# A change to a kernel

A Trainium2 kernel in Tile. Each change is traced through the code before it is run; then its result is given, and at the end why.

## The inputs

From the reference program:

~~~python
D_MODEL = 1024
BATCH = 1
SEQ = 512
DEPTH = 1
PLE_DIM = 256
CONV_WIDTH = 1024
CONV_K = 3
N_HEADS = 4
QK_DIM = 1024
V_DIM = 2048
DK = QK_DIM // N_HEADS
DV = V_DIM // N_HEADS
CHUNK = 64
EPS = 1e-6
SPLIT_SIZES = (CONV_WIDTH, CONV_WIDTH, CONV_WIDTH, CONV_WIDTH,
               QK_DIM, QK_DIM, V_DIM, V_DIM, V_DIM, N_HEADS, N_HEADS,
               D_MODEL, D_MODEL)
N_IN = sum(SPLIT_SIZES)
SPLIT_POINTS = tuple(int(s) for s in np.cumsum(SPLIT_SIZES)[:-1])
kernel_name = "hybrid_shortconv_mlstm_gated_merge"
_drawn_inputs = setup_inputs
def setup_inputs(seed: int = 0) -> dict:
    key = jax.random.key(seed)
    ks = jax.random.split(key, 16)
    nrm = jax.random.normal
    f32 = jnp.float32
    x = nrm(ks[0], (BATCH, SEQ, D_MODEL), f32)
    p = nrm(ks[1], (DEPTH, BATCH, SEQ, PLE_DIM), f32)
    g_mix = 1.0 + 0.02 * nrm(ks[2], (DEPTH, D_MODEL), f32)
    w_in = nrm(ks[3], (DEPTH, D_MODEL, N_IN), f32) * D_MODEL ** -0.5
    conv_w = nrm(ks[4], (DEPTH, CONV_K, CONV_WIDTH), f32) * CONV_K ** -0.5
    conv_b = 0.02 * nrm(ks[5], (DEPTH, CONV_WIDTH), f32)
    w_a_out = nrm(ks[6], (DEPTH, CONV_WIDTH, D_MODEL), f32) * CONV_WIDTH ** -0.5
    gb_noise = 0.1 * nrm(ks[7], (DEPTH, 2 * N_HEADS), f32)
    f_offset = jnp.concatenate([jnp.zeros((N_HEADS,), f32), jnp.linspace(3.0, 6.0, N_HEADS, dtype=f32)])
    b_gates = gb_noise + f_offset
    g_head = 1.0 + 0.02 * nrm(ks[8], (DEPTH, V_DIM), f32)
    w_b_out = nrm(ks[9], (DEPTH, V_DIM, D_MODEL), f32) * V_DIM ** -0.5
    w_o = nrm(ks[10], (DEPTH, D_MODEL, D_MODEL), f32) * D_MODEL ** -0.5
    g_ple = 1.0 + 0.02 * nrm(ks[11], (DEPTH, D_MODEL), f32)
    w_ple_gate = nrm(ks[12], (DEPTH, D_MODEL, D_MODEL), f32) * D_MODEL ** -0.5
    w_ple = nrm(ks[13], (DEPTH, PLE_DIM, D_MODEL), f32) * PLE_DIM ** -0.5
    g_final = 1.0 + 0.02 * nrm(ks[14], (D_MODEL,), f32)
    return {"x": x, "p": p, "g_mix": g_mix, "w_in": w_in, "conv_w": conv_w,
            "conv_b": conv_b, "w_a_out": w_a_out, "b_gates": b_gates,
            "g_head": g_head, "w_b_out": w_b_out, "w_o": w_o, "g_ple": g_ple,
            "w_ple_gate": w_ple_gate, "w_ple": w_ple, "g_final": g_final}
def setup_inputs(seed=0):
    import zlib
    import numpy as np
    out = dict(_drawn_inputs(seed))
    spreads = {}
    factors = {'g_mix': 4.185,
     'conv_b': 44.696,
     'g_head': 64.0,
     'g_ple': 64.0,
     'g_final': 8.251,
     'p': 8.0,
     'w_ple_gate': 8.0,
     'w_ple': 8.0}
    for name, (base, spread) in spreads.items():
        noise = np.random.default_rng([zlib.crc32(name.encode()), seed]).standard_normal(out[name].shape)
        drawn = base * np.exp(spread * noise) if base else spread * noise
        out[name] = __import__('jax').numpy.asarray(drawn.astype(out[name].dtype))
    for name, factor in factors.items():
        out[name] = (out[name] * factor).astype(out[name].dtype)
    return out
~~~

## The kernel

This version passes the check below.

~~~python
from collections import deque
from contextlib import ExitStack
import concourse.bass as bass
import concourse.tile as tile
from concourse import mybir
from concourse.masks import make_identity
from concourse._compat import with_exitstack
F32 = mybir.dt.float32
F32R = mybir.dt.float32r
AF = mybir.ActivationFunctionType
ALU = mybir.AluOpType
P = 128
S = 512
NT = S // P
D = 1024
KT = D // P
PLE = 256
NH = 4
DK = 256
DV = 512
EPS = 1e-6
NEG = -1e30
XA, BA, CA, ZA = 0, 1024, 2048, 3072
Q, K, V, O, ZB = 4096, 5120, 6144, 8192, 10240
IG, GA, GB = 12288, 12296, 13320
HC = 4
HH = HC // 2
CW = 512
NRAW = 4
@with_exitstack
def hybrid_block(ctx, tc, x, p, g_mix, w_in, conv_w, conv_b, w_a_out, b_gates, g_head,
                 w_b_out, w_o, g_ple, w_ple_gate, w_ple, g_final, out):
    nc = tc.nc
    act, dve, pool, pe = nc.scalar, nc.vector, nc.gpsimd, nc.tensor
    ET = mybir.EngineType
    ctx.enter_context(tc.manual_schedule(engines={ET.PE, ET.Activation, ET.DVE, ET.Pool}))
    const = ctx.enter_context(tc.tile_pool(name="const", bufs=1))
    wraw = ctx.enter_context(tc.tile_pool(name="wraw", bufs=NRAW))
    wsplit = ctx.enter_context(tc.tile_pool(name="wsplit", bufs=2))
    ps_mm = ctx.enter_context(tc.tile_pool(name="ps_mm", bufs=4, space=bass.MemoryType.PSUM))
    ps_x = ctx.enter_context(tc.tile_pool(name="ps_x", bufs=4, space=bass.MemoryType.PSUM))
    dram = ctx.enter_context(tc.tile_pool(name="dram", bufs=1, space=bass.MemoryType.DRAM))
    def open_pool(name, bufs=1, **kw):
        c = tc.tile_pool(name=name, bufs=bufs, reuse_waits="tile", **kw)
        return c, c.__enter__()
    def close(*cs):
        for c in cs:
            c.__exit__(None, None, None)
    w_in_v = w_in[0].rearrange("(kt p) n -> p kt n", p=P)
    w_a_v = w_a_out[0].rearrange("(kt p) n -> p kt n", p=P)
    w_b_v = w_b_out[0].rearrange("(kt p) n -> p kt n", p=P)
    w_o_v = w_o[0].rearrange("(kt p) n -> p kt n", p=P)
    w_pg_v = w_ple_gate[0].rearrange("(kt p) n -> p kt n", p=P)
    w_ple_v = w_ple[0].rearrange("(kt p) n -> p kt n", p=P)
    chunks, operands = [], []
    H2 = S // 2
    def chunk(view, k0, pieces):
        got, pos = [], 0
        for c, n in pieces:
            got.append((view[:, k0:k0 + HC, c:c + n], slice(0, HC), slice(pos, pos + n)))
            pos += n
        chunks.append(got)
        return len(chunks) - 1
    def block(view, pieces, halves=(0, HC)):
        for k0 in halves:
            operands.append((chunk(view, k0, pieces), []))
    def pair(view, c1, c2):
        b11, b21, b12, b22 = (chunk(view, k, [(c, CW)]) for c, k in ((c1, 0), (c1, HC), (c2, 0), (c2, HC)))
        operands.extend([(b11, [(b11, b12)]), (b21, [(b12, b22)]), (b11, [(b11, b22)]), (b22, []), (b11, [(b11, b21)]),
                         (b12, []), (b11, [])])
    chunks.append([(w_ple_v[:, k:k + 1, n * CW:(n + 1) * CW], slice(2 * n + k, 2 * n + k + 1), slice(0, CW))
                   for n in range(2) for k in range(2)])
    operands.append((0, []))
    CONV = [[(o + c * P, P) for o in (XA, CA, BA, ZA)] for c in range(KT)]
    block(w_in_v, CONV[0])
    pair(w_in_v, GB, GB + CW)
    for h in range(NH):
        block(w_in_v, [(Q + h * DK, DK), (K + h * DK, DK)])
        pair(w_in_v, V + h * DV, O + h * DV)
        if h % 2 == 0:
            pair(w_in_v, ZB + h * DV, ZB + (h + 1) * DV)
    pair(w_in_v, GA, GA + CW)
    for n in range(2):
        block(w_b_v, [(n * CW, CW)], range(0, 16, HC))
    for c in range(1, KT):
        block(w_in_v, CONV[c])
    for view in (w_a_v, w_o_v, w_pg_v):
        for n in range(2):
            block(view, [(n * CW, CW)])
    last_use = {}
    for i, (r, add) in enumerate(operands):
        last_use[r] = i
        for to, _ in add:
            last_use[to] = i
    state = {"raw": 0, "split": 0, "use": 0}
    raws, splits, pieces, active = {}, {}, deque(), []
    def load_raw(between=None):
        i = state["raw"]
        state["raw"] += 1
        raws[i] = wraw.tile([P, HC, CW], F32, name=f"wraw{i}", tag="wraw")
        for src, ks, cs in chunks[i]:
            nc.sync.dma_start(raws[i][:, ks, cs], src)
            if between:
                between = between()
    def load_free():
        while state["raw"] < len(chunks) and len(raws) < NRAW:
            load_raw()
    def split_tiles(i, h):
        parts = [wsplit.tile([P, HH, CW], F32R, name=f"w{u}{i}{h}", tag=f"w{u}{h}", align_bytes=256)
                 for u in ("hi", "lo")]
        splits.setdefault(i, []).append(parts)
        return raws[operands[i][0]][:, HH * h:HH * h + HH, :], *parts
    def split_half(i, h, e_lo=None):
        t, hi, lo = split_tiles(i, h)
        act.activation(hi, t, AF.Copy)
        (e_lo or dve).tensor_tensor(lo, t, hi.bitcast(F32), ALU.subtract)
        ks = slice(HH * h, HH * h + HH)
        for to, c in operands[i][1]:
            nc.gpsimd.dma_start(raws[to][:, ks, :], chunks[c][0][0][:, ks, :], accum_op=ALU.add)
        if h == 1:
            done(i)
    def done(i):
        for c in [c for c in raws if last_use[c] == i]:
            del raws[c]
        load_free()
    def queue_split():
        i = state["split"]
        if i < len(operands):
            state["split"] = i + 1
            pieces.extend((i, h) for h in range(2))
    def next_operand():
        i = state["use"]
        state["use"] += 1
        while pieces:
            split_half(*pieces.popleft())
        queue_split()
        got = splits.pop(i)
        return [[got[kt // HH][u][:, kt % HH, :] for kt in range(HC)] for u in range(2)]
    def tick():
        if pieces:
            split_half(*pieces.popleft())
        for g in list(active):
            if next(g, True):
                active.remove(g)
    def step(task=None):
        tick()
        if task is not None:
            active.append(task)
    def drain():
        while active:
            tick()
    def tasks(*parts):
        for f in parts:
            if f:
                f()
            yield
    def mm3(ps, a, b, first, last, **kw):
        pe.matmul(ps, lhsT=a[0], rhs=b[0], start=first, stop=False, **kw)
        pe.matmul(ps, lhsT=a[0], rhs=b[1], start=False, stop=False, **kw)
        pe.matmul(ps, lhsT=a[1], rhs=b[0], start=False, stop=last, **kw)
    def cut(hi, lo, src, scale=None):
        if scale is None:
            act.activation(hi, src, AF.Copy)
            dve.tensor_tensor(lo, src, hi.bitcast(F32), ALU.subtract)
        else:
            act.activation(hi, src, AF.Copy, scale=scale)
            dve.scalar_tensor_tensor(lo, src, scale, hi.bitcast(F32), ALU.mult, ALU.subtract)
    def newton(e, a, r):
        dve.tensor_tensor(e, a, r, ALU.mult)
        dve.tensor_tensor(e, e, r, ALU.mult)
        dve.tensor_scalar(e, e, -0.5, 1.5, ALU.mult, ALU.add)
    ident = const.tile([P, P], F32, name="ident")
    make_identity(nc, ident)
    cmask = const.tile([P, P], F32, name="cmask")
    pool.memset(cmask, 0.0)
    pool.affine_select(out=cmask, in_=cmask, compare_op=ALU.is_ge, fill=NEG, base=0,
                       pattern=[[1, P]], channel_multiplier=-1)
    mhalf = const.tile([P, NT], F32, name="mhalf")
    pool.memset(mhalf, -0.5)
    ones = const.tile([P, 1], F32, name="ones")
    dve.memset(ones, 1.0)
    nmr = const.tile([64, S], F32R, name="nmr", align_bytes=256)
    pool.memset(nmr.bitcast(F32), 0.0)
    sel = const.tile([64, NH, P], F32R, name="sel", align_bytes=256)
    pool.memset(sel.bitcast(F32), 0.0)
    ple_d = dram.tile([P, NT, D], F32, name="ple_d")
    yt_d = [[dram.tile([P, 4, S], F32, name=f"yt_d{h}{u}") for u in range(2)] for h in range(NH - 1)]
    ya_d = [dram.tile([P, S], F32, name=f"ya_d{u}") for u in range(2)]
    sg_d = [dram.tile([P, NT, CW], F32, name=f"sg_d{g}") for g in range(4)]
    z_d = {h: dram.tile([P, NT, DV], F32, name=f"z_d{h}") for h in (1, 3)}
    m_d = [dram.tile([P, NT, CW], F32, name=f"m_d{n}") for n in range(2)]
    hn_ctx, hnp = open_pool("hn", side="right")
    hn_hi = hnp.tile([P, KT, S], F32R, name="hn_hi", align_bytes=256)
    hn_lo = hnp.tile([P, KT, S], F32R, name="hn_lo", align_bytes=256)
    hn = (hn_hi, hn_lo)
    hs_ctx, hsp = open_pool("hs", side="right")
    hs = [[hsp.tile([P, HC, H2], F32R, name=f"hs{i}{u}", align_bytes=256) for u in range(2)] for i in range(4)]
    tp_ctx, tp = open_pool("temps")
    def temp(tag, name=None, dt=F32):
        return tp.tile([P, S], dt, name=name or tag, tag=tag, bufs={"c": 3}.get(tag, 2))
    def bank(m):
        return ps_mm.tile([P, S], F32, name="mm", tag=("ma", "mb")[m // 2], bufs=2)
    def block_fm(post=None):
        pss = [None] * 4
        for c in range(2):
            w = next_operand()
            for m in range(4):
                if c == 0:
                    pss[m] = bank(m)
                for kt in range(HC):
                    mm3(pss[m], [u[kt][:, m * P:(m + 1) * P] for u in w], [u[:, c * HC + kt, :] for u in hn],
                        c == 0 and kt == 0, c == 1 and kt == HC - 1)
                step(post(m, pss[m]) if c == 1 else None)
    def block_tm(lhs, post):
        pss = [None] * NT
        for c, (parts, k0) in enumerate(lhs):
            w = next_operand()
            for t in range(NT):
                if c == 0:
                    pss[t] = bank(t)
                for kt in range(HC):
                    mm3(pss[t], [u[:, k0 + kt, t * P:(t + 1) * P] for u in parts], [u[kt] for u in w],
                        c == 0 and kt == 0, c == len(lhs) - 1 and kt == HC - 1)
                step(post(t, pss[t]) if c == len(lhs) - 1 else None)
    def strassen(lhs, sink):
        acc, bb, cc, sn, sv = ([None, None] for _ in range(5))
        def product(j, banks, tag, task):
            w = next_operand()
            for i in range(2):
                if tag:
                    banks[i] = ps_mm.tile([P, CW], F32, name="mm", tag=tag, bufs=2)
                for kt in range(HC):
                    mm3(banks[i], [u[:, kt, i * P:(i + 1) * P] for u in lhs[j]], [u[kt] for u in w],
                        bool(tag) and kt == 0, kt == HC - 1, skip_group_check=not tag)
                step(task(i))
        def snap(to, i, tag, src, scale):
            to[i] = temp(tag)
            act.activation(to[i], src, AF.Copy, scale=scale)
        def out(u, v, op):
            c = temp("c")
            dve.tensor_tensor(c, u, v, op)
            return c
        def t1(i):
            snap(sn, i, "s", acc[i], 1.0)
            yield
        def t2(i):
            yield from sink(0, i, out(sn[i], bb[i], ALU.add))
        def t3(i):
            snap(sv, i, "v", cc[i], 1.0)
            yield
        def t5(i):
            snap(sn, i, "s", acc[i], -1.0)
            yield from sink(1, i, out(sn[i], cc[i], ALU.subtract))
        def t6(i):
            snap(sn, i, "s", acc[i], -1.0)
            yield from sink(1, 2 + i, out(sn[i], sv[i], ALU.subtract))
        product(0, acc, "ma", t1)
        product(1, bb, "mb", t2)
        product(2, cc, "mb", t3)
        product(3, cc, None, lambda i: None)
        product(4, acc, None, t5)
        product(5, acc, None, t6)
        product(6, acc, None, lambda i: sink(0, 2 + i, acc[i]))
    def conv_tasks(c, put):
        w = [cw[:, j * KT + c:j * KT + c + 1] for j in range(3)]
        t = {}
        def xa(ps):
            t["x"] = temp("e", "cx")
            act.activation(t["x"], ps, AF.Copy)
            yield
        def ca(ps):
            u, v = temp("c", "cu"), temp("c", "cv")
            t["v"] = v
            dve.tensor_tensor(u, t["x"], ps, ALU.mult)
            dve.tensor_scalar(v, u, w[2], None, ALU.mult)
            for j in range(2):
                n = S - 2 + j
                dve.scalar_tensor_tensor(v[:, S - n:], u[:, :n], w[j], v[:, S - n:], ALU.mult, ALU.add)
            yield
        def ba(ps):
            dve.scalar_tensor_tensor(t["v"], t["v"], cb[:, c:c + 1], ps, ALU.add, ALU.mult)
            yield
        def za(ps):
            z = temp("e", "cz")
            act.activation(z, ps, AF.Sigmoid)
            dve.tensor_tensor(z, z, ps, ALU.mult)
            pool.tensor_tensor(t["v"], t["v"], z, ALU.mult)
            yield
            put(t["v"])
        return lambda m, ps: (xa, ca, ba, za)[m](ps)
    start_ctx, sp = open_pool("start")
    pin = sp.tile([P, NT, PLE], F32, name="pin", tag="hsf0", align_bytes=256)
    def load_p(k):
        nc.sync.dma_start(pin[:, :, k * P:(k + 1) * P],
                          p[0, 0, :, k * P:(k + 1) * P].rearrange("(t p) c -> p t c", p=P))
    load_p(0)
    load_raw(lambda: load_p(1))
    pT = [sp.tile([P, 2, S], F32R, name=f"pT{i}", tag="pT" if i else "hsf1", align_bytes=256) for i in range(2)]
    wg = sp.tile([P, KT, P], F32R, name="wg", align_bytes=256)
    prow = sp.tile([64, P], F32, name="prow")
    wg_raw = sp.tile([P, KT, 2 * NH], F32, name="wg_raw")
    bg = sp.tile([NH, 2], F32, name="bg")
    ss = sp.tile([P, NT], F32, name="ss")
    tmp = [sp.tile([P, NT], F32, name=f"rtmp{i}") for i in range(3)]
    ples = [temp(u, f"ple{i}") for i, u in enumerate("ssvvccee")]
    xin = sp.tile([P, NT, D], F32, name="xin", tag="xin")
    hnf = sp.tile([P, KT, S], F32, name="hnf")
    sq = hnf[:, 0:2, :].rearrange("p k s -> p (k s)")
    for t in range(NT):
        nc.sync.dma_start(xin[:, t, :], x[0, t * P:(t + 1) * P, :])
    nc.sync.dma_start(prow[0:8, :], g_mix[0].rearrange("(c p) -> c p", p=P))
    nc.sync.dma_start(prow[8:32, :], conv_w[0].rearrange("j (c p) -> (j c) p", p=P))
    nc.sync.dma_start(prow[32:40, :], conv_b[0].rearrange("(c p) -> c p", p=P))
    nc.sync.dma_start(prow[40:56, :], g_head[0].rearrange("(c p) -> c p", p=P))
    nc.sync.dma_start(prow[56:64, :], g_ple[0].rearrange("(c p) -> c p", p=P))
    load_raw()
    nc.sync.dma_start(wg_raw, w_in_v[:, :, IG:IG + 2 * NH])
    nc.sync.dma_start(bg, b_gates[0].rearrange("(g h) -> h g", g=2))
    prm = const.tile([P, 64], F32, name="prm")
    gm = prm[:, 0:8]
    cw = prm[:, 8:32]
    cb = prm[:, 32:40]
    gh = prm[:, 40:56]
    gp = prm[:, 56:64]
    pool.memset(wg.bitcast(F32), 0.0)
    def turn_p(k):
        pt = ps_x.tile([P, S], F32, name="ptp", tag="x")
        for t in range(NT):
            pe.transpose(pt[:, t * P:(t + 1) * P], pin[:, t, k * P:(k + 1) * P], ident)
        return pt
    def square_x(t):
        act.activation(sq, xin[:, t, :], AF.Square, accum_out=ss[:, t:t + 1])
    def power_x(t):
        dve.tensor_scalar(tmp[0][:, t:t + 1], ss[:, t:t + 1], 1.0 / D, EPS, ALU.mult, ALU.add)
        pool.tensor_tensor(tmp[1][:, t:t + 1], tmp[0][:, t:t + 1], mhalf[:, :1], ALU.pow)
    def scale_x(t):
        a, r, e = (u[:, t:t + 1] for u in tmp)
        dve.scalar_tensor_tensor(e, r, a, r, ALU.mult, ALU.mult)
        dve.tensor_scalar(e, e, -0.5, 1.5, ALU.mult, ALU.add)
        dve.tensor_scalar(xin[:, t, :], xin[:, t, :], r, e, ALU.mult, ALU.mult)
    def turn_x(k):
        pt = ps_x.tile([P, S], F32, name="pt", tag="x")
        for t in range(NT):
            pe.transpose(pt[:, t * P:(t + 1) * P], xin[:, t, k * P:(k + 1) * P], ident)
        cut(hn_hi[:, k, :], hn_lo[:, k, :], pt, gm[:, k:k + 1])
        act.activation(hnf[:, k, :], pt, AF.Copy, scale=gm[:, k:k + 1])
    def keep_ple(t, n, ps, on_dve=False):
        u = ples[4 * n + t]
        if on_dve:
            dve.tensor_copy(u, ps)
        else:
            act.activation(u, ps, AF.Copy)
    for h in range(2):
        split_tiles(0, h)
    def split_quarter(q, e_lo):
        hi, lo = (u[:, q % HH, :] for u in splits[0][q // HH])
        raw = raws[0][:, q, :]
        act.activation(hi, raw, AF.Copy)
        e_lo.tensor_tensor(lo, raw, hi.bitcast(F32), ALU.subtract)
    for k in range(2):
        ptp = turn_p(k)
        split_quarter(k, dve)
        cut(pT[0][:, k, :], pT[1][:, k, :], ptp)
    split_quarter(2, pool)
    split_quarter(3, pool)
    state["split"] = 2
    del raws[0]
    for t in range(3):
        square_x(t)
    whi, wlo = ([splits[0][q // HH][u][:, q % HH, :] for q in range(4)] for u in range(2))
    state["use"] = 1
    splits.pop(0)
    def ple_part(ps, n, k, t):
        mm3(ps, [u[:, k, t * P:(t + 1) * P] for u in pT], [whi[2 * n + k], wlo[2 * n + k]], k == 0, k == 1)
    pss = [bank(t) for t in range(NT)]
    for k in range(2):
        for t in range(NT):
            ple_part(pss[t], 0, k, t)
    for t in range(3):
        keep_ple(t, 0, pss[t], True)
        if t < 2:
            power_x(t)
    keep_ple(3, 0, pss[3])
    square_x(3)
    scale_x(0)
    power_x(2)
    scale_x(1)
    power_x(3)
    scale_x(2)
    scale_x(3)
    pss = [bank(t) for t in range(NT)]
    for k, t in [(0, 0), (0, 1), (0, 2), (0, 3), (1, 0), (1, 1), (1, 2)]:
        ple_part(pss[t], 1, k, t)
    pt = ps_x.tile([P, S], F32, name="pt", tag="x")
    pe.transpose(pt[:, :64], prow, ident[:64, :64])
    dve.tensor_copy(prm, pt[:, :64])
    for t in range(2):
        keep_ple(t, 1, pss[t])
    split_half(1, 0, pool)
    for k in range(3):
        turn_x(k)
    ple_part(pss[3], 1, 1, 3)
    for t in range(2, NT):
        keep_ple(t, 1, pss[t])
    turn_x(3)
    split_half(1, 1, pool)
    for n in range(2):
        for t in range(NT):
            nc.sync.dma_start(ple_d[:, t, n * CW:(n + 1) * CW], ples[4 * n + t])
    load_free()
    pss = [bank(m) for m in range(4)]
    state["use"] = 2
    state["split"] = 3
    w = splits.pop(1)
    for h in range(2):
        for m in range(4):
            for kt in range(HH):
                mm3(pss[m], [u[:, kt, m * P:(m + 1) * P] for u in w[h]], [u[:, h * HH + kt, :] for u in hn],
                    h == 0 and kt == 0, False)
            if h == 0:
                turn_x(HC + m)
            elif m % 2:
                split_half(2, m // 2)
    for g in range(2):
        src = wg_raw[:, :, g * NH:(g + 1) * NH]
        dve.tensor_copy(wg[:, :, 32 * g:32 * g + NH], src)
        dve.tensor_tensor(wg[:, :, 64 + 32 * g:64 + 32 * g + NH], src,
                          wg[:, :, 32 * g:32 * g + NH].bitcast(F32), ALU.subtract)
    for r in (0, 32):
        dve.tensor_copy(sel[r:r + NH], ident[r:r + NH, r:r + NH].unsqueeze(2).broadcast_to([NH, NH, P]))
    psg = ps_x.tile([P, S], F32, name="psg", tag="x")
    for k in range(KT):
        pe.matmul(psg, lhsT=wg[:, k, :], rhs=hn_hi[:, k, :], start=k == 0, stop=False)
        pe.matmul(psg, lhsT=wg[:, k, :], rhs=hn_lo[:, k, :], start=False, stop=k == KT - 1)
    a11, a12 = (hnf[:, c * HC:(c + 1) * HC, :H2] for c in range(2))
    a21, a22 = (hnf[:, c * HC:(c + 1) * HC, H2:] for c in range(2))
    hsf = [sp.tile([P, HC, H2], F32, name=f"hsf{i}", tag=f"hsf{i}", align_bytes=256) for i in range(2)]
    def left(i, dst, u, v, op, scale=1.0):
        pool.tensor_tensor(dst, u, v, op)
        yield
        act.activation(hs[i][0], dst, AF.Copy, scale=scale)
        dve.scalar_tensor_tensor(hs[i][1], dst, scale, hs[i][0].bitcast(F32), ALU.mult, ALU.subtract)
    left_sums = [(0, hsf[0], a22, a21, ALU.subtract), (1, hsf[1], hsf[0], a11, ALU.add, -1.0),
                 (3, a12, hsf[1], a12, ALU.subtract), (2, a21, a11, a21, ALU.subtract)]
    hq = [[u[:, c * HC:(c + 1) * HC, v * H2:(v + 1) * H2] for u in hn] for c, v in ((0, 0), (1, 0), (1, 1))]
    hn_lhs = [hq[0], hq[1], hs[0], hs[3], hs[1], hs[2], hq[2]]
    def keep_ya(v):
        hi, lo = (temp("s", f"ya{u}", F32R) for u in range(2))
        cut(hi, lo, v)
        for i, u in enumerate((hi, lo)):
            nc.gpsimd.dma_start(ya_d[i], u.bitcast(F32))
    post = conv_tasks(0, keep_ya)
    w = next_operand()
    for m in range(4):
        for kt in range(HC):
            mm3(pss[m], [u[kt][:, m * P:(m + 1) * P] for u in w], [u[:, HC + kt, :] for u in hn],
                False, kt == HC - 1)
        step(post(m, pss[m]))
        active.append(left(*left_sums[m]))
        next(active[-1])
    rows = sp.tile([NH, 8, S], F32, name="rows", tag="xin")
    li, lf, la, u1, off, bcf, ul0f, mxf = (rows[:, i, :] for i in range(8))
    bc, ul0, mx, lfv = (u.rearrange("h (t l) -> h t l", l=P) for u in (bcf, ul0f, mxf, lf))
    PAIR = {(j, t): t * (t + 1) // 2 + j for t in range(NT) for j in range(t + 1)}
    ul = rows[:, 2:5, :].rearrange("h a b -> h (a b)").rearrange("h (n s) -> h n s", s=P)
    negm, mrow = li, lf
    carry = const.tile([NH, NT], F32, name="carry")
    def gate_rows():
        for g, dst in enumerate((li, lf)):
            act.activation(dst, psg[64 + 32 * g:64 + 32 * g + NH, :], AF.Identity, bias=bg[:, g:g + 1])
            dve.tensor_tensor(dst, dst, psg[32 * g:32 * g + NH, :], ALU.add)
        yield
        act.activation(la, lf, AF.Abs)
        act.activation(la, la, AF.Exp, scale=-1.0)
        yield
        dve.tensor_scalar(u1, la, 1.0, None, ALU.add)
        dve.scalar_tensor_tensor(off, u1, 1.0, la, ALU.subtract, ALU.subtract)
        act.activation(la, u1, AF.Ln)
        yield
        dve.scalar_tensor_tensor(lf, lf, 0.0, off, ALU.min, ALU.add)
        dve.tensor_tensor(lf, lf, la, ALU.subtract)
        yield
        for t in range(NT):
            dve.tensor_tensor_scan(bc[:, t, :], ones[:NH].broadcast_to([NH, P]), lfv[:, t, :], 0.0, ALU.mult, ALU.add)
        yield
        dve.tensor_tensor(ul0f, li, bcf, ALU.subtract)
        dve.tensor_copy(ul[:, 0, :], ul0[:, 0, :])
        yield
        for t in range(1, NT):
            tot = bc[:, t - 1, P - 1:P]
            n0, n1 = PAIR[(0, t - 1)], PAIR[(0, t)]
            dve.tensor_scalar(ul[:, n1:n1 + t, :], ul[:, n0:n0 + t, :], tot, None, ALU.add)
            dve.tensor_copy(ul[:, n1 + t, :], ul0[:, t, :])
            if t == 2:
                yield
        for t in range(NT):
            if t == 0:
                init = -3.0e38
            else:
                dve.tensor_tensor(carry[:, t:t + 1], mx[:, t - 1, P - 1:P], bc[:, t - 1, P - 1:P], ALU.add)
                init = carry[:, t:t + 1]
            dve.tensor_tensor_scan(mx[:, t, :], ul0[:, t, :], ul0[:, t, :], init, ALU.max, ALU.max)
            if t % 2:
                yield
        dve.tensor_scalar(negm, mxf, -1.0, None, ALU.mult)
        dve.tensor_copy(nmr[0:NH], negm)
        yield
        dve.tensor_tensor(nmr[32:32 + NH], negm, nmr[0:NH].bitcast(F32), ALU.subtract)
        dve.tensor_tensor(mrow, negm, bcf, ALU.subtract)
        yield
        ptc = ps_x.tile([P, S], F32, name="ptc", tag="x")
        for n in PAIR.values():
            pe.transpose(ptc[:, 4 * n:4 * n + 4], ul[:, n, :], ident[:NH, :NH])
        for t in range(NT):
            pe.transpose(ptc[:, 40 + 4 * t:44 + 4 * t], mrow[:, t * P:(t + 1) * P], ident[:NH, :NH])
        yield
        dve.tensor_copy(colsb, ptc[:, :56])
        act.activation(enm.rearrange("p t h -> p (t h)"), colsb[:, 40:], AF.Exp)
    colsb = const.tile([P, 56], F32, name="colsb")
    enm = const.tile([P, NT, NH], F32, name="enm")
    def sink_gate(g):
        def sink(n, t, src):
            sg = temp("e", "sg")
            act.activation(sg, src, AF.Sigmoid)
            nc.gpsimd.dma_start(sg_d[g + n][:, t, :], sg)
            yield
        return sink
    active.append(gate_rows())
    strassen(hn_lhs, sink_gate(0))
    drain()
    close(start_ctx)
    POFF = [0, 512, 896, 1152]
    T0 = [0, 128, 256, 384]
    def ptile(u, j, t):
        a = POFF[j] + (t - j) * P
        return u[:, a:a + P]
    def turn(h, y, to=None):
        yt = to or [hp.tile([P, 4, S], F32R, name=f"yc{u}", tag=f"vv{u}", align_bytes=256) for u in range(2)]
        pts = {}
        for i in range(3):
            for v in range(2 * i - 2, 2 * i) if i else ():
                cut(*[u[:, v, :] for u in yt], pts[v], gh[:, 4 * h + v:4 * h + v + 1])
            for v in range(2 * i, 2 * i + 2) if i < 2 else ():
                pts[v] = ps_x.tile([P, S], F32, name="pty", tag="x")
                for t in range(NT):
                    pe.transpose(pts[v][:, t * P:(t + 1) * P], y[:, t, v * P:(v + 1) * P], ident)
            if i < 2:
                yield
        if not to:
            for u in range(2):
                nc.gpsimd.dma_start(yt_d[h][u], yt[u].bitcast(F32))
    def scores(h, qk, pr, pp):
        pnb = ps_x.tile([P, S], F32, name="pnb", tag="x")
        pe.matmul(pnb, lhsT=sel[:, h, :], rhs=nmr, start=True, stop=True)
        yield
        negb = hq2.tile([P, S], F32, name="negb")
        act.activation(negb, pnb, AF.Copy)
        negd = hq2.tile([P, NT, P], F32, name="negd")
        dve.tensor_tensor(negd, negb.rearrange("p (t l) -> p t l", l=P),
                          cmask.unsqueeze(1).broadcast_to([P, NT, P]), ALU.add)
        sc, e = {}, {}
        for k in range(NT + 3):
            if k < NT:
                t0 = min(T0[k], 256)
                sc[k] = ps_x.tile([P, S], F32, name="sc", tag="x")
                for d in range(2):
                    mm3(sc[k][:, t0:S], [u[:, 2 + d, k * P:(k + 1) * P] for u in qk],
                        [u[:, d, t0:S] for u in qk], d == 0, d == 1)
                e[k] = temp("e")
                for t in range(k, NT):
                    c = 4 * PAIR[(k, t)] + h
                    src = negd[:, t, :] if t == k else negb[:, t * P:(t + 1) * P]
                    act.activation(e[k][:, t * P:(t + 1) * P], src, AF.Exp, bias=colsb[:, c:c + 1])
            if 0 <= k - 1 < NT:
                j = k - 1
                sl = slice(POFF[j], POFF[j] + S - T0[j])
                dve.scalar_tensor_tensor(pp[:, sl], sc[j][:, T0[j]:], DK ** -0.5, e[j][:, T0[j]:], ALU.mult, ALU.mult)
                act.activation(pr[0][:, sl], pp[:, sl], AF.Copy)
            if 0 <= k - 2 < NT:
                j = k - 2
                sl = slice(POFF[j], POFF[j] + S - T0[j])
                dve.tensor_tensor(pr[1][:, sl], pp[:, sl], pr[0][:, sl].bitcast(F32), ALU.subtract)
            if 1 <= k - 3 + 0 < NT:
                j = k - 3
                sl = slice(POFF[j], POFF[j] + S - T0[j])
                pool.tensor_tensor(pp[:, T0[j]:S], pp[:, T0[j]:S], pp[:, sl], ALU.add)
            yield
    def head(h):
        qk, vv = [], []
        def cut_qk(m, ps):
            if not qk:
                qk.extend(hp.tile([P, 4, S], F32R, name=f"qk{i}", align_bytes=256) for i in range(2))
            cut(qk[0][:, m, :], qk[1][:, m, :], ps)
            yield
        block_fm(cut_qk)
        pr = [hq2.tile([P, 1280], F32R, name=f"pr{i}", align_bytes=256) for i in range(2)]
        pp = hq2.tile([P, 1280], F32, name="pp")
        gt = []
        def sink_vo(n, t, src):
            if n == 0:
                if not vv:
                    vv.extend(hp.tile([P, NT, DV], F32R, name=f"vv{i}", align_bytes=256) for i in range(2))
                act.activation(vv[0][:, t, :], src, AF.Copy)
                if t < 2:
                    yield
                dve.tensor_tensor(vv[1][:, t, :], src, vv[0][:, t, :].bitcast(F32), ALU.subtract)
            elif h % 2:
                so = temp("e", "so")
                act.activation(so, src, AF.Sigmoid)
                pool.tensor_tensor(gt[0][:, t, :], gt[0][:, t, :], so, ALU.mult)
            else:
                act.activation(gt[0][:, t, :], src, AF.Sigmoid)
            yield
        def begin():
            yield from scores(h, qk, pr, pp)
            gt.append(hp.tile([P, NT, DV], F32, name="gt", tag="qk0", align_bytes=256))
            if h % 2:
                nc.gpsimd.dma_start(gt[0], z_d[h])
        active.append(begin())
        strassen(hn_lhs, sink_vo)
        gt = gt[0]
        den, dabs, inv, hss, hr, *htmp = (cols[:, i, :] for i in range(8))
        y = hp.tile([P, NT, DV], F32, name="y", tag="qk1", align_bytes=256)
        def denominators(psd):
            dve.tensor_copy(den, psd[:, :NT])
            dve.scalar_tensor_tensor(dabs, den, -1.0, den, ALU.mult, ALU.max)
            dve.tensor_tensor(dabs, dabs, enm[:, :, h], ALU.max)
            dve.reciprocal(inv, dabs)
            yield
        def weighted_sum(t, ps):
            dve.tensor_scalar(y[:, t, :], ps, inv[:, t:t + 1], None, ALU.mult)
            junk = temp("e", "junk")
            act.activation(junk, y[:, t, :], AF.Square, accum_out=hss[:, t:t + 1])
            yield
        late = []
        for t in range(NT):
            ps = ps_x.tile([P, S], F32, name="pv", tag="x")
            for j in range(t + 1):
                mm3(ps, [ptile(u, j, t) for u in pr], [u[:, j, :] for u in vv], j == 0, j == t)
            if t == 1:
                psd = ps_x.tile([P, S], F32, name="psd", tag="x")
                for i in range(NT):
                    pe.matmul(psd[:, i:i + 1], lhsT=pp[:, i * P:(i + 1) * P], rhs=ones, start=True, stop=True)
            late.append(weighted_sum(t, ps))
            step()
            if t == 1:
                active.append(denominators(psd))
            if t >= 1:
                active.extend(late)
                late = []
        def norm(t):
            dve.scalar_tensor_tensor(y[:, t, :], y[:, t, :], hr[:, t:t + 1], gt[:, t, :], ALU.mult, ALU.mult)
        def rsqrt():
            a, r, e = htmp
            dve.tensor_scalar(a, hss, 1.0 / DV, EPS, ALU.mult, ALU.add)
            pool.tensor_tensor(r, a, mhalf, ALU.pow)
            yield
            newton(e, a, r)
            dve.tensor_tensor(hr, r, e, ALU.mult)
            for t in range(NT) if h % 2 else ():
                norm(t)
                if t == 1:
                    yield
        def sink_z(n, t, src):
            sz = temp("e", "sz")
            act.activation(sz, src, AF.Sigmoid)
            dve.tensor_tensor(sz, sz, src, ALU.mult)
            if n == 0:
                pool.tensor_tensor(gt[:, t, :], gt[:, t, :], sz, ALU.mult)
                yield
                norm(t)
            else:
                nc.gpsimd.dma_start(z_d[h + 1][:, t, :], sz)
            yield
        active.append(rsqrt())
        if h % 2 == 0:
            strassen(hn_lhs, sink_z)
        return y
    def finish(h, y, wait, to=None):
        for _ in range(wait):
            yield
        yield from turn(h, y, to)
    hp_ctx, hp = open_pool("heads")
    hq_ctx, hq2 = open_pool("scores")
    cols = hq2.tile([P, 8, NT], F32, name="cols")
    for h in range(NH):
        y = head(h)
        if h < NH - 1:
            active.append(finish(h, y, 2 + h % 2))
    yts = [[hp.tile([P, 4, S], F32R, name=f"yt0{u}", tag=f"vv{u}", align_bytes=256) for u in range(2)]]
    def load_yt(hh):
        for u in range(2):
            nc.sync.dma_start(yts[hh][u].bitcast(F32), yt_d[hh][u])
    load_yt(0)
    strassen(hn_lhs, sink_gate(2))
    drain()
    close(hq_ctx, hs_ctx)
    wb_ctx, wbp = open_pool("wb")
    for hh in range(1, NH):
        yts.append([wbp.tile([P, 4, S], F32R, name=f"yt{hh}{u}", align_bytes=256) for u in range(2)])
    load_yt(1)
    load_yt(2)
    active.append(finish(NH - 1, y, 0, yts[3]))
    def gate_heads(n):
        sgs = [temp(u, "sgb") for u in "ssvv"]
        for t in range(NT):
            nc.sync.dma_start(sgs[t], sg_d[n][:, t, :])
        def post(t, ps):
            mt = temp("c", "mt")
            dve.tensor_tensor(mt, sgs[t], ps, ALU.mult)
            nc.gpsimd.dma_start(m_d[n][:, t, :], mt)
            yield
        return post
    for n in range(2):
        block_tm([(yts[hh], 0) for hh in range(NH)], gate_heads(n))
    drain()
    close(wb_ctx, hp_ctx)
    mp_ctx, mp = open_pool("merge")
    m = mp.tile([P, NT, D], F32, name="m", tag="m")
    cv_ctx, cvp = open_pool("conv")
    ya = [cvp.tile([P, KT, S], F32R, name=f"ya{i}", align_bytes=256) for i in range(2)]
    for i in range(2):
        nc.sync.dma_start(ya[i][:, 0, :].bitcast(F32), ya_d[i])
    def put_ya(c):
        def put(v):
            act.activation(ya[0][:, c, :], v, AF.Copy)
            pool.tensor_tensor(ya[1][:, c, :], v, ya[0][:, c, :].bitcast(F32), ALU.subtract)
        return put
    for c in range(1, KT):
        block_fm(conv_tasks(c, put_ya(c)))
    drain()
    close(hn_ctx)
    mg_ctx, mgp = open_pool("merged", side="right")
    mg = [mgp.tile([P, KT, S], F32R, name=f"mg{i}", align_bytes=256) for i in range(2)]
    def turn_to(dst, src, n, scale=None):
        ks = range(n * HC, (n + 1) * HC)
        yield
        pts = {}
        for i in range(3):
            if i > 0:
                for k in ks[2 * i - 2:2 * i]:
                    cut(dst[0][:, k, :], dst[1][:, k, :], pts[k], scale[:, k:k + 1] if scale is not None else None)
            for k in ks[2 * i:2 * i + 2]:
                pts[k] = ps_x.tile([P, S], F32, name="ptk", tag="x")
                for t in range(NT):
                    pe.transpose(pts[k][:, t * P:(t + 1) * P], src[:, t, k * P:(k + 1) * P], ident)
            yield
    def gate_conv(n):
        sga = [temp(u, "sga") for u in "ssvv"]
        for t in range(NT):
            nc.sync.dma_start(sga[t], sg_d[2 + n][:, t, :])
            nc.sync.dma_start(m[:, t, n * CW:(n + 1) * CW], m_d[n][:, t, :])
        def post(t, ps):
            mc = m[:, t, n * CW:(n + 1) * CW]
            dve.tensor_tensor(sga[t], sga[t], ps, ALU.mult)
            dve.tensor_tensor(mc, mc, sga[t], ALU.add)
            yield
        return post
    for n in range(2):
        block_tm([(ya, 0), (ya, HC)], gate_conv(n))
        active.append(turn_to(mg, m, n))
    close(cv_ctx)
    ep_ctx, ep = open_pool("end")
    h2 = [ep.tile([P, KT, S], F32R, name=f"h2_{i}", align_bytes=256) for i in range(2)]
    xr = mp.tile([P, NT, D], F32, name="xr")
    for t in range(NT):
        nc.gpsimd.dma_start(xr[:, t, :], x[0, t * P:(t + 1) * P, :])
    gfin = ep.tile([P, D], F32, name="gfin")
    nc.gpsimd.dma_start(gfin, g_final.partition_broadcast(P))
    ple = ep.tile([P, NT, D], F32, name="ple")
    nc.gpsimd.dma_start(ple, ple_d)
    ess = ep.tile([P, NT, 2], F32, name="ess")
    etot = ep.tile([P, NT], F32, name="etot")
    er = ep.tile([P, NT], F32, name="er")
    etmp = [ep.tile([P, NT], F32, name=f"etmp{i}") for i in range(3)]
    half = [slice(0, CW), slice(CW, D)]
    def add_residual(n):
        def post(t, ps):
            sl = xr[:, t, half[n]]
            dve.tensor_tensor(sl, sl, ps, ALU.add)
            sq = temp("c", "esq")
            act.activation(sq, sl, AF.Square, accum_out=ess[:, t, n:n + 1])
            yield
        return post
    for n in range(2):
        block_tm([(mg, 0), (mg, HC)], add_residual(n))
        active.append(turn_to(h2, xr, n, gp))
    def norm_scale():
        yield
        a, r, e = etmp
        dve.tensor_tensor(etot, ess[:, :, 0], ess[:, :, 1], ALU.add)
        dve.tensor_scalar(a, etot, 1.0 / D, EPS, ALU.mult, ALU.add)
        pool.tensor_tensor(r, a, mhalf, ALU.pow)
        yield
        newton(e, a, r)
        dve.tensor_tensor(er, r, e, ALU.mult)
    active.append(norm_scale())
    fss = ep.tile([P, NT, 4], F32, name="fss")
    xg = mp.tile([P, NT, D], F32, name="xg", tag="m")
    def gated(ps, t, c, i):
        sl = xr[:, t, c]
        g, sq = (temp(u)[:, :c.stop - c.start] for u in "ec")
        act.activation(g, ps, AF.Sigmoid, scale=er[:, t:t + 1])
        dve.tensor_tensor(g, g, ple[:, t, c], ALU.mult)
        dve.tensor_tensor(sl, sl, g, ALU.add)
        act.activation(sq, sl, AF.Square, accum_out=fss[:, t, i:i + 1])
    def gate_embedding(t, ps):
        gated(ps, t, half[0], 0)
        yield
    block_tm([(h2, 0), (h2, HC)], gate_embedding)
    drain()
    base = ep.tile([P, NT], F32, name="base")
    dve.tensor_scalar(base, fss[:, :, 0], 1.0 / D, EPS, ALU.mult, ALU.add)
    wl = []
    def last_part(t, cs, a, b, ps):
        for c in cs:
            if c == len(wl):
                wl.append(next_operand())
            for kt in range(HC):
                mm3(ps[:, :b - a], [u[:, c * HC + kt, t * P:(t + 1) * P] for u in h2],
                    [u[kt][:, a:b] for u in wl[c]], c == 0 and kt == 0, c == 1 and kt == HC - 1)
            tick()
    def power(t, i):
        a, r, _ = (u[:, t:t + 1] for u in etmp)
        dve.tensor_scalar(a, fss[:, t, i:i + 1], 1.0 / D, base[:, t:t + 1], ALU.mult, ALU.add)
        pool.tensor_tensor(r, a, mhalf[:, :1], ALU.pow)
    def final(t):
        a, r, e = (u[:, t:t + 1] for u in etmp)
        dve.scalar_tensor_tensor(e, r, a, r, ALU.mult, ALU.mult)
        dve.tensor_scalar(e, e, -0.5, 1.5, ALU.mult, ALU.add)
        for n in range(2):
            y = temp("sv"[n], "y")
            dve.tensor_scalar(y, xg[:, t, half[n]], r, e, ALU.mult, ALU.mult)
            nc.sync.dma_start(out[0, t * P:(t + 1) * P, half[n]], y)
    def weighted(t, c):
        pool.tensor_tensor(xg[:, t, c], xr[:, t, c], gfin[:, c], ALU.mult)
    pss = [bank(t) for t in range(NT)]
    for t in range(2):
        last_part(t, [0], 0, CW, pss[t])
    for t in range(3):
        last_part(t, [1] if t < 2 else [0, 1], 0, CW, pss[t])
    psl = ps_x.tile([P, S], F32, name="mml", tag="x")
    last_part(3, [0, 1], 0, CW // 2, pss[3])
    last_part(3, [0, 1], CW // 2, CW, psl)
    for t in range(NT):
        weighted(t, half[0])
    q = [slice(CW, CW + CW // 2), slice(CW + CW // 2, D)]
    gated(pss[0], 0, half[1], 1)
    power(0, 1)
    weighted(0, half[1])
    gated(pss[1], 1, half[1], 1)
    final(0)
    power(1, 1)
    weighted(1, half[1])
    final(1)
    gated(pss[2], 2, half[1], 1)
    power(2, 1)
    weighted(2, half[1])
    gated(pss[3][:, :CW // 2], 3, q[0], 1)
    weighted(3, q[0])
    final(2)
    gated(psl[:, :CW // 2], 3, q[1], 2)
    dve.tensor_scalar(base[:, 3:4], fss[:, 3, 1:2], 1.0 / D, base[:, 3:4], ALU.mult, ALU.add)
    weighted(3, q[1])
    power(3, 2)
    final(3)
    close(ep_ctx, mp_ctx, tp_ctx, mg_ctx)
_INS = ["x", "p", "g_mix", "w_in", "conv_w", "conv_b", "w_a_out", "b_gates", "g_head",
        "w_b_out", "w_o", "g_ple", "w_ple_gate", "w_ple", "g_final"]
def kernel(**inputs):
    import numpy as np
    import concourse.bacc as bacc
    from concourse.bass_utils import run_bass_kernel_spmd as run
    nc = bacc.Bacc("TRN2", target_bir_lowering=False, num_devices=1)
    arrays, args = {}, []
    for name in _INS:
        a = np.ascontiguousarray(inputs[name])
        arrays[f"in_{name}"] = a
        args.append(nc.dram_tensor(f"in_{name}", a.shape, mybir.dt.from_np(a.dtype), kind="ExternalInput").ap())
    args.append(nc.dram_tensor("out_0", (1, S, D), F32, kind="ExternalOutput").ap())
    with tile.TileContext(nc) as tc:
        hybrid_block(tc, *args)
    r = run(nc, [arrays], core_ids=[0])
    return r.results[0]["out_0"]
~~~

## The check

Each version is built for the chip and then run in the instruction-level simulator with its race detector on. The run must end, and the outputs must be finite and agree with the reference within bounds. A version can fail by a data race, a semaphore race, a deadlock, NaN or inf, wrong values, a read of memory that it has not written, or a refusal by the build. The simulator fills memory that was never written with NaN and refuses most reads of bytes that still belong to an earlier tile. Tile gives a tile its slot at its first write; tiles of one tag take their slots in the order in which the code first writes them, while other ready work may be reordered; a deadlock over slots is found when the kernel is built.

## Change 1, to the kernel above

~~~diff
--- before.py
+++ after.py
@@ -93,7 +93,7 @@
         for to, _ in add:
             last_use[to] = i
     state = {"raw": 0, "split": 0, "use": 0}
-    raws, splits, pieces, active = {}, {}, deque(), []
+    raws, splits, pieces, active, fresh = {}, {}, deque(), [], []
     def load_raw(between=None):
         i = state["raw"]
         state["raw"] += 1
@@ -137,23 +137,17 @@
         got = splits.pop(i)
         return [[got[kt // HH][u][:, kt % HH, :] for kt in range(HC)] for u in range(2)]
     def tick():
+        new = [g for g in fresh if not next(g, True)]
+        fresh.clear()
         if pieces:
             split_half(*pieces.popleft())
-        for g in list(active):
-            if next(g, True):
-                active.remove(g)
-    def step(task=None):
+        active[:] = [g for g in active if not next(g, True)] + new
+    def step(*some):
         tick()
-        if task is not None:
-            active.append(task)
+        fresh.extend(g for g in some if g is not None)
     def drain():
-        while active:
+        while active or fresh:
             tick()
-    def tasks(*parts):
-        for f in parts:
-            if f:
-                f()
-            yield
     def mm3(ps, a, b, first, last, **kw):
         pe.matmul(ps, lhsT=a[0], rhs=b[0], start=first, stop=False, **kw)
         pe.matmul(ps, lhsT=a[0], rhs=b[1], start=False, stop=False, **kw)
@@ -198,8 +192,9 @@
     tp_ctx, tp = open_pool("temps")
     def temp(tag, name=None, dt=F32):
         return tp.tile([P, S], dt, name=name or tag, tag=tag, bufs={"c": 3}.get(tag, 2))
-    def bank(m):
-        return ps_mm.tile([P, S], F32, name="mm", tag=("ma", "mb")[m // 2], bufs=2)
+    order = ["ma", "mb"]
+    def bank(m, tag=None):
+        return ps_mm.tile([P, S], F32, name="mm", tag=tag or order[m // 2], bufs=2)
     def block_fm(post=None):
         pss = [None] * 4
         for c in range(2):
@@ -228,7 +223,7 @@
             w = next_operand()
             for i in range(2):
                 if tag:
-                    banks[i] = ps_mm.tile([P, CW], F32, name="mm", tag=tag, bufs=2)
+                    banks[i] = bank(i, tag)
                 for kt in range(HC):
                     mm3(banks[i], [u[:, kt, i * P:(i + 1) * P] for u in lhs[j]], [u[kt] for u in w],
                         bool(tag) and kt == 0, kt == HC - 1, skip_group_check=not tag)
@@ -244,23 +239,31 @@
             snap(sn, i, "s", acc[i], 1.0)
             yield
         def t2(i):
-            yield from sink(0, i, out(sn[i], bb[i], ALU.add))
+            c = out(sn[i], bb[i], ALU.add)
+            yield
+            yield from sink(0, i, c)
         def t3(i):
             snap(sv, i, "v", cc[i], 1.0)
             yield
         def t5(i):
             snap(sn, i, "s", acc[i], -1.0)
-            yield from sink(1, i, out(sn[i], cc[i], ALU.subtract))
+            c = out(sn[i], cc[i], ALU.subtract)
+            yield
+            yield from sink(1, i, c)
         def t6(i):
             snap(sn, i, "s", acc[i], -1.0)
-            yield from sink(1, 2 + i, out(sn[i], sv[i], ALU.subtract))
-        product(0, acc, "ma", t1)
-        product(1, bb, "mb", t2)
-        product(2, cc, "mb", t3)
+            c = out(sn[i], sv[i], ALU.subtract)
+            yield
+            yield from sink(1, 2 + i, c)
+        a, b = order
+        product(0, acc, a, t1)
+        product(1, bb, b, t2)
+        product(2, cc, b, t3)
         product(3, cc, None, lambda i: None)
         product(4, acc, None, t5)
         product(5, acc, None, t6)
         product(6, acc, None, lambda i: sink(0, 2 + i, acc[i]))
+        order.reverse()
     def conv_tasks(c, put):
         w = [cw[:, j * KT + c:j * KT + c + 1] for j in range(3)]
         t = {}
@@ -343,7 +346,7 @@
         for t in range(NT):
             pe.transpose(pt[:, t * P:(t + 1) * P], xin[:, t, k * P:(k + 1) * P], ident)
         cut(hn_hi[:, k, :], hn_lo[:, k, :], pt, gm[:, k:k + 1])
-        act.activation(hnf[:, k, :], pt, AF.Copy, scale=gm[:, k:k + 1])
+        pool.tensor_tensor(hnf[:, k, :], hn_hi[:, k, :].bitcast(F32), hn_lo[:, k, :].bitcast(F32), ALU.add)
     def keep_ple(t, n, ps, on_dve=False):
         u = ples[4 * n + t]
         if on_dve:
@@ -421,6 +424,32 @@
                 turn_x(HC + m)
             elif m % 2:
                 split_half(2, m // 2)
+    a11, a12 = (hnf[:, c * HC:(c + 1) * HC, :H2] for c in range(2))
+    a21, a22 = (hnf[:, c * HC:(c + 1) * HC, H2:] for c in range(2))
+    hsf = [sp.tile([P, HC, H2], F32, name=f"hsf{i}", tag=f"hsf{i}", align_bytes=256) for i in range(2)]
+    pool.tensor_tensor(hsf[0], a22, a21, ALU.subtract)
+    pool.tensor_tensor(hsf[1], hsf[0], a11, ALU.add)
+    pool.tensor_tensor(a12, hsf[1], a12, ALU.subtract)
+    pool.tensor_tensor(a21, a11, a21, ALU.subtract)
+    def left():
+        for i, src, scale in ((0, hsf[0], 1.0), (3, a12, 1.0), (1, hsf[1], -1.0), (2, a21, 1.0)):
+            act.activation(hs[i][0], src, AF.Copy, scale=scale)
+            dve.scalar_tensor_tensor(hs[i][1], src, scale, hs[i][0].bitcast(F32), ALU.mult, ALU.subtract)
+            yield
+    hq = [[u[:, c * HC:(c + 1) * HC, v * H2:(v + 1) * H2] for u in hn] for c, v in ((0, 0), (1, 0), (1, 1))]
+    hn_lhs = [hq[0], hq[1], hs[0], hs[3], hs[1], hs[2], hq[2]]
+    def keep_ya(v):
+        hi, lo = (temp("v", f"ya{u}", F32R) for u in range(2))
+        cut(hi, lo, v)
+        for i, u in enumerate((hi, lo)):
+            nc.gpsimd.dma_start(ya_d[i], u.bitcast(F32))
+    post = conv_tasks(0, keep_ya)
+    w = next_operand()
+    for m in range(4):
+        for kt in range(HC):
+            mm3(pss[m], [u[kt][:, m * P:(m + 1) * P] for u in w], [u[:, HC + kt, :] for u in hn],
+                False, kt == HC - 1)
+        step(post(m, pss[m]))
     for g in range(2):
         src = wg_raw[:, :, g * NH:(g + 1) * NH]
         dve.tensor_copy(wg[:, :, 32 * g:32 * g + NH], src)
@@ -432,32 +461,6 @@
     for k in range(KT):
         pe.matmul(psg, lhsT=wg[:, k, :], rhs=hn_hi[:, k, :], start=k == 0, stop=False)
         pe.matmul(psg, lhsT=wg[:, k, :], rhs=hn_lo[:, k, :], start=False, stop=k == KT - 1)
-    a11, a12 = (hnf[:, c * HC:(c + 1) * HC, :H2] for c in range(2))
-    a21, a22 = (hnf[:, c * HC:(c + 1) * HC, H2:] for c in range(2))
-    hsf = [sp.tile([P, HC, H2], F32, name=f"hsf{i}", tag=f"hsf{i}", align_bytes=256) for i in range(2)]
-    def left(i, dst, u, v, op, scale=1.0):
-        pool.tensor_tensor(dst, u, v, op)
-        yield
-        act.activation(hs[i][0], dst, AF.Copy, scale=scale)
-        dve.scalar_tensor_tensor(hs[i][1], dst, scale, hs[i][0].bitcast(F32), ALU.mult, ALU.subtract)
-    left_sums = [(0, hsf[0], a22, a21, ALU.subtract), (1, hsf[1], hsf[0], a11, ALU.add, -1.0),
-                 (3, a12, hsf[1], a12, ALU.subtract), (2, a21, a11, a21, ALU.subtract)]
-    hq = [[u[:, c * HC:(c + 1) * HC, v * H2:(v + 1) * H2] for u in hn] for c, v in ((0, 0), (1, 0), (1, 1))]
-    hn_lhs = [hq[0], hq[1], hs[0], hs[3], hs[1], hs[2], hq[2]]
-    def keep_ya(v):
-        hi, lo = (temp("s", f"ya{u}", F32R) for u in range(2))
-        cut(hi, lo, v)
-        for i, u in enumerate((hi, lo)):
-            nc.gpsimd.dma_start(ya_d[i], u.bitcast(F32))
-    post = conv_tasks(0, keep_ya)
-    w = next_operand()
-    for m in range(4):
-        for kt in range(HC):
-            mm3(pss[m], [u[kt][:, m * P:(m + 1) * P] for u in w], [u[:, HC + kt, :] for u in hn],
-                False, kt == HC - 1)
-        step(post(m, pss[m]))
-        active.append(left(*left_sums[m]))
-        next(active[-1])
     rows = sp.tile([NH, 8, S], F32, name="rows", tag="xin")
     li, lf, la, u1, off, bcf, ul0f, mxf = (rows[:, i, :] for i in range(8))
     bc, ul0, mx, lfv = (u.rearrange("h (t l) -> h t l", l=P) for u in (bcf, ul0f, mxf, lf))
@@ -468,6 +471,8 @@
     def gate_rows():
         for g, dst in enumerate((li, lf)):
             act.activation(dst, psg[64 + 32 * g:64 + 32 * g + NH, :], AF.Identity, bias=bg[:, g:g + 1])
+        yield
+        for g, dst in enumerate((li, lf)):
             dve.tensor_tensor(dst, dst, psg[32 * g:32 * g + NH, :], ALU.add)
         yield
         act.activation(la, lf, AF.Abs)
@@ -475,6 +480,7 @@
         yield
         dve.tensor_scalar(u1, la, 1.0, None, ALU.add)
         dve.scalar_tensor_tensor(off, u1, 1.0, la, ALU.subtract, ALU.subtract)
+        yield
         act.activation(la, u1, AF.Ln)
         yield
         dve.scalar_tensor_tensor(lf, lf, 0.0, off, ALU.min, ALU.add)
@@ -520,12 +526,12 @@
     enm = const.tile([P, NT, NH], F32, name="enm")
     def sink_gate(g):
         def sink(n, t, src):
-            sg = temp("e", "sg")
+            sg = temp("e", "sg") if n == 0 and t > 1 else src
             act.activation(sg, src, AF.Sigmoid)
             nc.gpsimd.dma_start(sg_d[g + n][:, t, :], sg)
             yield
         return sink
-    active.append(gate_rows())
+    active.extend((left(), gate_rows()))
     strassen(hn_lhs, sink_gate(0))
     drain()
     close(start_ctx)
@@ -642,11 +648,10 @@
                 for i in range(NT):
                     pe.matmul(psd[:, i:i + 1], lhsT=pp[:, i * P:(i + 1) * P], rhs=ones, start=True, stop=True)
             late.append(weighted_sum(t, ps))
-            step()
-            if t == 1:
-                active.append(denominators(psd))
-            if t >= 1:
-                active.extend(late)
+            if t == 0:
+                step()
+            else:
+                step(*([denominators(psd)] if t == 1 else []), *late)
                 late = []
         def norm(t):
             dve.scalar_tensor_tensor(y[:, t, :], y[:, t, :], hr[:, t:t + 1], gt[:, t, :], ALU.mult, ALU.mult)
~~~

### Trace

**1. Hunks in order.**
- `fresh` list is added. `tick()` now runs the fresh tasks first, then one split piece, then `active`, and appends survivors. `step(*some)` fills `fresh`. `drain` covers both lists. `tasks` is removed.
- `bank(m, tag)` takes its tag from `order`; `strassen` takes `a, b = order` and reverses it at its end. PSUM tags ma/mb, two slots each.
- t2, t5 and t6 gain a `yield` between the `c` temp and the sink.
- `hnf` is written by Pool as `hn_hi + hn_lo` instead of by Activation from PSUM.
- The four Pool sums on `hsf0`, `hsf1`, `a12`, `a21` move ahead of the last conv half-block. `left` becomes one generator. `keep_ya` uses tag "v". The wg/sel/psg code moves behind the conv half-block.
- `gate_rows` gains two yields.
- `sink_gate` works in place on `src`, except for PSUM sources.
- The pv loop passes its tasks through `step`.

**2. Is `tick` itself sound?** `new` is built, `fresh` is cleared, then `active[:]` is rebuilt. A generator appending to `active` during the rebuild would have its task run in that same tick. The generator bodies (`begin`, `turn`, `rsqrt`, sinks, `gate_rows`, `turn_to`) contain no `active.append` and no `step`; the appends stand in `head` and at top level. `tasks` has no caller left in the printed text.

**3. PSUM accumulation inside `strassen`.** Name ticks product.i. t1(0) runs at 0.1 and t1(1) at 1.0. t2(0) at 1.1 reads bb[0], t2(1) at 2.0 reads bb[1]. cc[0] takes bb[0]'s slot in product 2, i=0, after 1.1; cc[1] takes bb[1]'s after 2.0. t3(0) at 2.1 snaps cc[0] before product 3, i=0 adds to it; t3(1) at 3.0 comes before product 3, i=1. t5(0) at 4.1 and t5(1) at 5.0 precede product 5 on the same banks; t6(0) at 5.1 and t6(1) at 6.0 precede product 6. Does the new yield move any of these reads? No: `snap` and `out` both stand before the `yield`.

**4. Bank reversal.** At the end acc (tag a) is still read: sink(0,2) at 6.1, sink(0,3) in the next tick, T1. The next `block_fm` takes tag b for m=0,1. Those banks were cc, last read by t5 at 4.1 and 5.0. m=2 and m=3 take acc's slots after T1. Following that block, a `strassen` takes acc from pss[0], pss[1] (read in the ticks of m=1 and m=2), and bb from pss[2], pss[3] (read by the tick of m=3 and by 0.0). `a, b = order` is read per call, so the tags agree. Eight calls leave the order as it began. Each reused slot has its reads issued first.

**5. Tag "c", three slots.** t2(0) 1.1 slot 1, t2(1) 2.0 slot 2, t5(0) 4.1 slot 3, t5(1) 5.0 slot 1, t6(0) 5.1 slot 2, t6(1) 6.0 slot 3. With `sink_vo`, t2(0)'s tile is read at 2.0 and 2.1, t2(1)'s at 2.1 and 3.0. t5(0)'s sink is at 5.0, so slot 3 is free at 6.0 even though fresh t6(1) goes ahead of the older tasks. In the first call (which slot is which shifts by the earlier cu and cv), `cv` is last read by `keep_ya` at 0.1, while t2 allocates at 1.1.

**6. Tags "s", "v", "e".** Fresh t1(0) at 0.1 takes an "s" before the older za task's `keep_ya` in that same tick; `keep_ya` now takes both "v" slots instead, and t3 wants those at 2.1, behind DMAs issued at 0.1. "e": `scores` allocates e[0..3] at 0.1, 1.0, 1.1, 2.0, each read one tick later. No sink takes an "e" in that span, since `so` first appears at 5.0. cx is read by ca in the following tick. No slot waits on a reader that sits behind it.

**7. In-place `sink_gate`.** n=0, t=0,1 and n=1 have `src` = an SBUF temp c; Activation reads and writes the same [P,S] range elementwise, and the DMA reads it after. For n=0, t>1 the source is PSUM, which DMA cannot reach; the condition `n == 0 and t > 1` gives it an "e" tile.

**8. Pool's `hnf`.** The operands are SBUF only, so the Trainium skill's SBUF and PSUM pages permit Pool here. Both halves are written by `cut` one line earlier. `sq` aliases hnf[:,0:2]; square_x(3) is issued before turn_x(0), so the overwrite follows it under Tile's tracking. hi plus lo recovers the value up to the rounding of lo, which matches the operands the matmuls use.

**9. Pool sums moved.** turn_x(4..7) are issued in the h==0 pass, before the sums. `hsf0` takes pin's slot after `turn_p`; `hsf1` takes pT[0]'s after `ple_part(pss[3], 1, 1, 3)`. Sizes are 4 KiB each. The order is a22−a21, +a11, then a12 and a21 in place, so a21's old value is used first. `left` fills hs[0] at 0.0, hs[3] at 0.1, hs[1] at 1.0, hs[2] at 1.1, with scale −1 on index 1. The first matmul on hs[0] is product 2, after 1.1.

**10. Gates.** psg's matmuls follow the wg copies and the memset. `gate_rows` holds psg over 0.0 and 0.1. About fifteen ticks are needed; `strassen` gives 14 and `drain` the rest, before `close(start_ctx)`. `off` is computed before `la` is overwritten by Ln, and `ul` overlays la, u1, off only later. colsb and nmr are therefore written before head 0.

**11. Heads.** `begin` is in `active`; at 0.0 fresh cut_qk(3) runs and `scores` issues only pnb; qk is first read at 0.1. `gt` is appended at 4.0, first sink use 5.0. vv[3] is written in the tick of t=0 of the pv loop, and read at t=3. Denominators run ahead of ws0 and ws1 in the tick of t=2, so `inv` exists. ws3 is fresh and runs before `rsqrt`, so hss is whole. pv3, the fifth "x" tile, takes psd's slot after the denominators' copy.

**12. `finish` against `norm`.** Even head: sink_z(0,3) runs at T1, norm(3) at T2, `turn` begins at T3 after two waits. Odd head 1: `rsqrt` takes T1, T2, T3 and `turn` begins at T4. The y reads end at T5; the next cut_qk writes the shared qk1 slot at T6. This is the tightest place and it holds. Later, `turn_to` yields first, and fresh post(3) runs ahead of it.

**13. Engine order.** Each engine listed in `manual_schedule` keeps trace order, and every dependence found points backward in it, including the Pool DMAs behind the new sums, so no cycle appears.

**14. Weighing.** No fault was found. The riskiest access is the sink with norm(3) before the transposes of y, closed by `finish(h, y, 2 + h % 2)`. The forecast is that it passes.

Verdict before the run: it passes the check (chance of passing: 88 in 100).

### Result

The version passed the check. It also gave the right result on a Trainium2 chip.

## Why change 1 passed

A near version deadlocked:

~~~text
DeadlockException: Deadlock detected!
Tile ya1_601 (needed by I-603, InstTensorTensor from kernel.py::158) is waiting for a slot of tag 's' of pool 'temps' (bufs=2); all of that tag's slots are held by s_586, ya0_600.
Tile wraw8_695 (needed by I-696, InstDMACopy from kernel.py::102) is waiting for a slot of tag 'wraw' of pool 'wraw' (bufs=4); all of that tag's slots are held by wraw3_339, wraw5_343, wraw6_445, wraw7_593.
If the tiles on a line above must be live at the same time, raise bufs= for their tag or give some of them another tag.
  line 886, in kernel: with tile.TileContext(nc) as tc:
~~~

From that version to this one:

~~~diff
--- before.py
+++ after.py
@@ -440,5 +440,5 @@
     hn_lhs = [hq[0], hq[1], hs[0], hs[3], hs[1], hs[2], hq[2]]
     def keep_ya(v):
-        hi, lo = (temp("s", f"ya{u}", F32R) for u in range(2))
+        hi, lo = (temp("v", f"ya{u}", F32R) for u in range(2))
         cut(hi, lo, v)
         for i, u in enumerate((hi, lo)):
~~~

It could most easily have broken in tick 0.1 of the first `strassen`. The new `tick` runs `fresh` before `active`, so `t1(0)` takes an "s" slot for `sn[0]`. The older `za` task then resumes and calls `keep_ya`. That snap is released only by the DVE add in `t2(0)`, at 1.1.

In the near version `keep_ya` also asked for two "s" tiles. The message lists the two slots as `s_586, ya0_600`, with `ya1_601`, needed by I-603, a TensorTensor, waiting for one of them; I-603 is likely the subtract in `cut`. That subtract also reads ya0, so ya0 cannot go first. The add that frees `s_586` stands behind it in DVE's kept order. The waiting `wraw8_695` is likely a consequence, since later splits cannot run.

`temp("v", f"ya{u}", F32R)` removes the cycle. `t3(0)` wants "v" only at 2.1, after the cut and the DMAs are issued at 0.1.

The kernel before the change used "s" safely: its `tick` ran `active` in append order, so `keep_ya` took both slots ahead of `t1(0)`. The rule comes from the code (two slots, kept engine order) and the message.

The trace in hindsight. The forecast was right. Step 6 decided it: fresh `t1(0)` takes an "s" before `keep_ya`, which takes "v", wanted next at 2.1. Recounted, these hold: eight `strassen` calls, three-slot "c" use, fifteen resumptions of `gate_rows` against 14 ticks, and T3 and T4 for `turn`.



Step 14 ranked `finish(h, y, 2 + h % 2)` as the riskiest place; the near run shows that the "s" slots broke first, a place step 6 had already closed. Step 13's no-cycle claim is settled by the build for this version. The pass and the correct chip result also settle the doubts over the reversed banks and the in-place `sink_gate`.

To carry over. When a change makes new tasks run ahead of older ones on engines kept in trace order, recount each tag's first writes in the new order. Check that no tile waits for a slot whose releasing read stands behind it on the same engine.
